# Transformer block: two attentions, pooling branch, gated merge, convolutional feed-forward

A Trainium2 kernel in raw Bass, and a series of changes to it. Each change is traced through the code, then its result is given.

The kernel normalises 512 tokens of width 1024, runs softmax attention, stick-breaking attention and a pooled branch, merges them under gates, adds the residual, and ends in a gated feed-forward block with a three-tap convolution. Most weights arrive as numbered units in two `w_raw` slots; the scalar engine copies each into `w_hi`, the vector engine (for unit 1 the GpSimd engine) puts the remainder into `w_lo`, and the tensor engine forms each product from three matmuls over these parts. Results build up in the eight banks of `ps`, from which the scalar and vector engines read. Counting semaphores order everything: `w_landed`, `hi_ready`, `lo_ready` and `unit_done` follow the units, while `x1_acc`, `x1_ready`, `x1_t_done`, `cin_ready` and `bank_done` follow the residual, transpose, convolution and output stages. The last down unit finishes the banks one by one, and the vector engine adds `x1` into `out_sb`, which is stored piece by piece.

## The inputs

The reference program's inputs, by name, type and shape:

~~~text
x: float32 [1, 512, 1024]
norm_mix: float32 [1, 1024]
w_in: float32 [1, 1024, 6656]
b_gate: float32 [1, 3072]
q_norm_a: float32 [1, 64]
k_norm_a: float32 [1, 64]
rel_bias_a: float32 [1, 8, 192]
w_pool: float32 [1, 4, 128, 128]
pool_scale: float32 [1, 512]
w_branch_a: float32 [1, 512, 1024]
w_branch_b: float32 [1, 512, 1024]
w_branch_c: float32 [1, 512, 1024]
w_out: float32 [1, 1024, 1024]
norm_ffn: float32 [1, 1024]
w_up: float32 [1, 1024, 5632]
conv_w: float32 [1, 3, 5632]
conv_b: float32 [1, 5632]
w_down: float32 [1, 2816, 1024]
~~~

## The kernel

This version passes the check below. Parts that the changes do not touch are left out, as marked.

~~~python
import concourse.bass as bass
from concourse import mybir
from contextlib import ExitStack
FP32 = mybir.dt.float32
F32R = mybir.dt.float32r
ACT = mybir.ActivationFunctionType
ALU = mybir.AluOpType
P = 128
S = 512
TT = S // P
D = 1024
KD = D // P
HD = 64
PAIRS = 4
WB = 512
KB = WB // P
FF = 2816
KF = FF // P
EPS = 1e-6
REL = 192
REL_ROW = 640
MASKED = -1e30
WINDOWS = (2, 4, 8, 16)
GROUPS = (3, 2, 1, 0)
UNIT = KD * P
Q_A, K_A, V_A, Q_B, K_B, V_B, U_C, GATE = 0, 4, 8, 12, 16, 20, 24, 28
N_QK0 = 0
N_VA = 2
N_VB = 6
N_SLOT = 10
N_MERGE = N_SLOT + 4 * 8 + 2
N_OUT = N_MERGE + 3 * KD
N_UP = N_OUT + KD
N_DOWN = N_UP + 2 * KF
N_END = N_DOWN + KF
S_OFF = (896, 1024, 512, 0)
T_OFF = (0, 512, 1024, 896)
SCORES = 1280
PROJ = (0, 1)
HEAD = (5, 2)
V_A_BANKS = (2, 3, 4, 5)
V_B_BANKS = (6, 7, 0, 1)
PAR_BANK = 6
MIX = 4
def build(nc, x, norm_mix, w_in, b_gate, q_norm_a, k_norm_a, rel_bias_a, w_pool, pool_scale,
          w_branch_a, w_branch_b, w_branch_c, w_out, norm_ffn, w_up, conv_w, conv_b, w_down, out):
    ctx = ExitStack()
    with ctx:
        def sb(name, shape, dt=FP32):
            return ctx.enter_context(nc.sbuf_tensor(name, shape, dt))
        def sem(name):
            return ctx.enter_context(nc.semaphore(name))
        def region(kb, *specs):
            with ExitStack() as scope:
                if kb:
                    scope.enter_context(nc.sbuf_tensor(f"below_{specs[0][0]}", [P, 256 * kb], FP32))
                return [scope.enter_context(nc.sbuf_tensor(n, s, d)) for n, s, d in specs]
# ... lines 58 to 80 left out
        def pcol(where, i):
            t, c = where
            return par[:, t, c + i:c + i + 1] if isinstance(i, int) else par[:, t, bass.ds(i + c, 1)]
# ... lines 84 to 119 left out
        ps = ctx.enter_context(nc.psum_tensor("ps", [P, 8, S], FP32))
        frow_dram = nc.dram_tensor("rel_bias_rows", (8, REL_ROW), FP32, kind="Internal").ap()
# ... lines 122 to 173 left out
        def r32(ap):
            return ap.bitcast(FP32)
        def own(h):
            return slice(HD * h, HD * h + HD)
        def segs():
            return [(qt, S_OFF[qt], P * (qt + 1)) for qt in (3, 2, 1, 0)]
        def seg2(qt):
            return S_OFF[qt] + (0, 1, 2, 3)[(3, 2, 0, 1).index(qt)]
# ... lines 182 to 188 left out
        wd_v = w_down[0].rearrange("(k p) (h c) -> p k h c", p=P, h=2)
        out_v = out[0].rearrange("(t p) (h d) -> p t h d", p=P, h=2)
        @block.sync
        def _(sp):
            for t in range(TT):
                sp.dma_start(x_in[:, t, :], xw[:, t, :]).then_inc(x_landed[t], 16)
                if t == 0:
                    sp.dma_start(g_row[:, :], norm_mix[0].rearrange("(k c) -> k c", c=P)).then_inc(gmix_landed, 16)
            def load(n, slot, halves):
                if not (isinstance(n, int) and n < 2):
                    sp.wait_ge(lo_ready, n - 1)
                for i, src in enumerate(halves):
                    k, c = src.shape[1], src.shape[-1]
                    dst = w_raw[:, slot, i * k * c:(i + 1) * k * c].rearrange("p (k c) -> p k c", k=k)
                    sp.dma_start(dst, src).then_inc(w_landed[slot], 16)
            def cols(n, slot, view, j):
                load(n, slot, [view[:, 0:4, j, :], view[:, 4:8, j, :]])
            def values(n0, c0):
                for u in range(4):
                    load(n0 + u, u % 2, [win_c[:, 2 * u + i:2 * u + i + 1, c0:c0 + WB] for i in range(2)])
            cols(N_QK0, 0, win_v, Q_A)
            cols(N_QK0 + 1, 1, win_v, K_A)
            sp.wait_ge(rows_zero, 1)
            for src, (t, c), n in ((conv_w[0, 0], CW0, 44), (conv_w[0, 1], CW1, 44), (b_gate[0], BG, 24),
                                   (norm_ffn[0], GF, 8), (conv_w[0, 2], CW2, 44),
                                   (conv_b[0], CB, 44), (pool_scale[0], PSC, 4)):
                sp.dma_start(rows[c:c + n, t, :], src.rearrange("(r c) -> r c", c=P)).then_inc(rows_landed, 16)
            for src, (t, c) in ((q_norm_a, GQ), (k_norm_a, GK)):
                for i in range(2):
                    sp.dma_start(rows[c:c + 1, t, i * HD:(i + 1) * HD], src[:, :]).then_inc(rows_landed, 16)
            sp.dma_start(frow[:, 1, 0:REL], rel_bias_a[0]).then_inc(rel_landed, 16)
            values(N_VA, V_A * P)
            values(N_VB, V_B * P)
            def slot(s, qj, kj):
                b = N_SLOT + 4 * s
                cols(b, 0, win_v, qj)
                cols(b + 1, 1, win_v, kj)
                cols(b + 2, 0, win_v, GATE + 2 * s)
                cols(b + 3, 1, win_v, GATE + 2 * s + 1)
            slot(0, Q_A + 1, K_A + 1)
            with sp.Fori(1, 3) as s:
                slot(s, s + (Q_A + 1), s + (K_A + 1))
            slot(3, Q_B, K_B)
            with sp.Fori(4, 7) as s:
                slot(s, s + (Q_B - 3), s + (K_B - 3))
            b = N_SLOT + 28
            for i, g in enumerate(GROUPS):
                cols(b + i, i % 2, win_v, U_C + g)
            sp.wait_ge(negmax_ready, 8 * TT)
            sp.dma_start(wp_raw[:, :, :], w_pool[0].rearrange("g c e -> c g e")).then_inc(wp_landed, 16)
            for i in range(2):
                cols(b + 4 + i, i, win_v, GATE + 14 + i)
            with sp.Fori(0, KD // 2) as mm:
                for i in range(2):
                    m = mm * 2 + i
# ... lines 244 to 246 left out
                    load(n + 2, i, [wc_v[:, 0:2, m, :], wc_v[:, 2:4, m, :]])
            sp.wait_ge(pl_ready, 4)
            sp.dma_start(x_re[:, :, :], xw).then_inc(xre_landed, 16)
            with sp.Fori(0, KD // 2) as kk:
                for i in range(2):
                    load(kk * 2 + (N_OUT + i), i, [wo_v[:, bass.ds(kk * 2 + i, 1), h, :] for h in range(2)])
            with sp.Fori(0, KF) as j:
                cols(j * 2 + N_UP, 0, wu_v, j)
                cols(j * 2 + (N_UP + 1), 1, wu_v, j + KF)
            with sp.Fori(0, KF // 2) as kk:
                for i in range(2):
                    load(kk * 2 + (N_DOWN + i), i, [wd_v[:, bass.ds(kk * 2 + i, 1), h, :] for h in range(2)])
            for b8 in range(7):
                sp.wait_ge(out_ready, b8 + 1)
                sp.dma_start(out_v[:, b8 // 2, b8 % 2, :], out_sb[:, b8, :]).then_inc(out_stored, 16)
            sp.wait_ge(out_ready, 8)
            sp.dma_start(out_v[:, TT - 1, 1, 0:S // 2], out_sb[:, 7, 0:S // 2]).then_inc(out_stored, 16)
            sp.wait_ge(out_stored, 9 * 16)
        @block.gpsimd
        def _(pool):
            pool.memset(rows[:, :, :], 0.0).then_inc(rows_zero, 1)
            pool.memset(ident[:, :], 0.0).then_inc(const_step, 1)
            pool.memset(r32(ones_all[:, :]), 1.0)
            pool.memset(eps[:, :], EPS)
            pool.memset(masked[:, 0, :], MASKED)
            pool.memset(masked[:, 1, :], 0.0)
            pool.memset(ident_b[:, :], 0.0)
            pool.memset(causal_b[:, :], 0.0).then_inc(const_step, 1)
            pool.wait_ge(const_step, 2)
# ... lines 276 to 282 left out
            pool.wait_ge(lo_ready, N_QK0 + 1)
            pool.tensor_tensor(w_lo[:, 1, :], w_raw[:, 1, :], r32(w_hi[:, 1, :]), ALU.subtract).then_inc(lo_ready, 1)
            pool.wait_ge(frow_ready, 3)
            pool.dma_start(frow_dram[:, :], frow[:, 0, :]).then_inc(frow_stored, 16)
            pool.wait_ge(frow_stored, 16)
            windows = bass.AP(frow_dram.tensor, 0, [[REL_ROW, 8], [1, P], [1, S]])
            def bias_load(hh, h):
                if not (isinstance(hh, int) and hh < 2):
                    pool.wait_ge(negmax_ready, hh * 4 - 4)
                pool.dma_start(bias_rev[:, h, :], windows[hh, :, :]).then_inc(bias_landed, 16)
                pool.wait_ge(bias_landed, hh * 16 + 16)
                pool.tensor_tensor(bias_rev[0:HD, h, 0:HD], masked[0:HD, 0, :], masked[0:HD, 1, :], ALU.add)\
                    .then_inc(bias_ready, 1)
            bias_load(0, 0)
            bias_load(1, 1)
            def newton_k(pair):
                pool.wait_ge(expq_done, pair * 2 + 2)
                pool.tensor_tensor(nt[:, 1, :], rn[:, 1, :], rn[:, 1, :], ALU.mult).then_inc(newton_step, 1)
                pool.wait_ge(newton_step, pair + 1)
                pool.tensor_tensor(nt[:, 1, :], nt[:, 1, :], sq[:, 1, :], ALU.mult).then_inc(rn_ready, 1)
            def o_split_lo(s, h):
                pool.wait_ge(o_hi_ready, s * 2 + h + 1)
                pool.tensor_tensor(o_lo[own(h), s, :], o_sum[own(h), h, :], r32(o_hi[own(h), s, :]), ALU.subtract)\
                    .then_inc(o_lo_ready, 1)
                pool.wait_ge(o_lo_ready, s * 2 + h + 1)
# ... lines 308 to 350 left out
        def _(act_e):
            a = act_e
            act = nc.scalar.activation
            def hi(n, slot):
                a.wait_ge(w_landed[slot], ((n // 2 + 1) * 32) if isinstance(n, int) else 0)
                if not (isinstance(n, int) and n < 2):
                    a.wait_ge(unit_done, n - 1)
                act(w_hi[:, slot, :], w_raw[:, slot, :], ACT.Copy).then_inc(hi_ready, 1)
            def hi_at(n, slot, half):
                a.wait_ge(w_landed[slot], half * 32 + 32)
                a.wait_ge(unit_done, n - 1)
                act(w_hi[:, slot, :], w_raw[:, slot, :], ACT.Copy).then_inc(hi_ready, 1)
            a.preload_act_table_set("natural_log_exp_and_others")
            a.wait_ge(const_ready, 1)
# ... lines 365 to 377 left out
            def after(n):
                hi(n + 2, n % 2)
            def proj_a(t, i, bank, used, prev):
                a.wait_ge(unit_done, used)
                if prev:
                    a.wait_ge(qk_lo_ready, t - 1)
                act(qk_raw[:, i, :], ps[:, bank, :], ACT.Copy).then_inc(proj_raw, 1)
                act(sq[:, i, :], ps[:, bank, :], ACT.Square).then_inc(proj_sq, 1)
# ... lines 386 to 396 left out
            def hat_hi(t, i):
                a.wait_ge(hat_ready, t + 1)
                act(qk_hi[:, i, :], qk_raw[:, i, :], ACT.Copy).then_inc(qk_hi_ready, 1)
# ... lines 400 to 431 left out
            def v_split_hi(s, v, pair):
                if not (isinstance(s, int) and s == 0):
                    a.wait_ge(pv_done, s * 2)
                for h in range(2):
                    last = act(v_st[:, h, :, own(h)], v[:, :, bass.ds(pair * P + h * HD, HD)], ACT.Copy)
                last.then_inc(v_hi_ready, 1)
            def pt_split_hi(s, h, first):
                a.wait_ge(t_done, s * 2 + h + 1)
                if not first:
                    a.wait_ge(pv_done, s * 2 + h)
                flat = ps[:, HEAD[h]:HEAD[h] + 3, :].rearrange("p b c -> p (b c)")[:, 0:SCORES]
                act(pt_hi[:, :], flat, ACT.Copy).then_inc(pt_hi_ready, 1)
            def o_part(s, h):
                a.wait_ge(pv_done, s * 2 + h + 1)
                if not (isinstance(s, int) and s == 0):
                    a.wait_ge(o_lo_ready, s * 2 + (h - 1))
                act(o_sum[own(1 - h), h, :], ps[own(1 - h), HEAD[h], :], ACT.Copy).then_inc(o_part_ready, 1)
            def o_split_hi(s, h):
                a.wait_ge(o_sum_ready, s * 2 + h + 1)
                act(o_hi[own(h), s, :], o_sum[own(h), h, :], ACT.Copy).then_inc(o_hi_ready, 1)
            def gate_store(g, bank, used):
                a.wait_ge(unit_done, used)
                dst = gates[:, g, :]
                act(dst, ps[:, bank, :], ACT.Identity, bias=pcol(BG, g)).then_inc(gate_stored, 1)
# ... lines 456 to 526 left out
            def u_store(i, bank):
                a.wait_ge(unit_done, b + i + 1)
                if i == 0:
                    a.wait_ge(u_init, 1)
                act(u_pad[:, GROUPS[i], 16:16 + S], ps[:, bank, :], ACT.Copy).then_inc(u_stored, 1)
# ... lines 532 to 541 left out
            def pl_hi_split(i):
                a.wait_ge(pl_ready, i + 1)
                if i >= 2:
                    a.wait_ge(mix_done, i - 1)
                act(pl_hi[:, i % 2, :], pl[:, :], ACT.Copy).then_inc(pl_hi_ready, 1)
            def oc_split_hi(i):
                a.wait_ge(mix_done, i + 1)
                g = GROUPS[i]
                act(oc_hi[:, g, :], ps[:, MIX + i, :], ACT.Copy, scale=pcol(PSC, g)).then_inc(oc_hi_ready, 1)
# ... lines 551 to 575 left out
                        g = gates[:, m + KD * br, :]
                        last = act(g, g, ACT.Sigmoid)
                    last.then_inc(sig_ab, 1)
                    hi_at(n + 2, i, h3 + ((N_MERGE + 3 * i + 2) // 2))
                    hi_at(n + 3, 1 - i, h3 + ((N_MERGE + 3 * i + 3) // 2))
                    a.wait_ge(unit_done, n + 2)
                    act(mg[:, 3, :], ps[:, 4 * i + 2, :], ACT.Sigmoid, bias=pcol(BG, m + 2 * KD)).then_inc(sig_c, 1)
                    hi_at(n + 4, i, h3 + ((N_MERGE + 3 * i + 4) // 2))
                    a.wait_ge(mg_ready, m + 1)
                    act(m_hi[:, m, :], mg[:, 0, :], ACT.Copy).then_inc(m_hi_ready, 1)
            a.preload_act_table_set("natural_log_exp_and_others")
            def x1_square(t):
                a.wait_ge(x1_ready, t + 1 if t < TT - 1 else TT + 1)
                act(sq_x1[:, :], x1[:, t, :], ACT.Square, accum_out=tok[:, 0, t:t + 1]).then_inc(x1_ssq, 1)
                a.wait_ge(x1_ssq, t + 1)
            for u in range(2, KD):
                hi(N_OUT + u, u % 2)
            hi(N_UP, 0)
            x1_square(0)
            x1_square(1)
            hi(N_UP + 1, 1)
            for k in range(KD):
                a.wait_ge(x1_t_done, k + 1)
                act(h_hi[:, k, :], ps[:, k, :], ACT.Copy, scale=pcol(GF, k)).then_inc(h2_hi, 1)
            x1_square(2)
            x1_square(3)
            act(tok[:, 2, :], tok[:, 0, :], ACT.Ln, scale=1.0 / D, bias=eps[:, :]).then_inc(x1_ln, 1)
            a.wait_ge(x1_ln, 1)
            act(tok[:, 3, :], tok[:, 2, :], ACT.Exp, scale=-0.5).then_inc(x1_exp, 1)
            a.preload_act_table(ACT.Sigmoid)
            hi(N_UP + 2, 0)
            a.wait_ge(r_in_psum, 1)
            act(r_ffn[:, :], ps[:, 4, :], ACT.Copy).then_inc(r_ready, 1)
            def up(jj, first):
                for i in range(2):
                    j = jj * 2 + i
                    n = jj * 4 + (N_UP + 2 * i)
                    for gv in range(2):
                        e = 2 * i + gv
                        if not (first and e in (0, 2)):
                            hi_at(n + gv + 2, gv, jj * 2 + (N_UP // 2 + i + 1))
                        a.wait_ge(cin_ready, jj * 4 + (e + 1))
                        if not first:
                            a.wait_ge(act_ready, jj * 2 + (i - 1))
                        act(conv_out[:, e, :], conv_in[:, e, 2:2 + S], ACT.Identity, scale=pcol(CW2, j + KF * gv),
                            bias=pcol(CB, j + KF * gv)).then_inc(tap_init, 1)
                    if first and i == 0:
                        hi(N_UP + 4, 0)
                    a.wait_ge(conv_done, jj * 4 + (2 * i + 1))
                    act(sg[:, i, :], conv_out[:, 2 * i, :], ACT.Sigmoid).then_inc(sg_ready, 1)
            def a_split(k, slot, first):
                a.wait_ge(act_ready, k + 1)
                if not first:
                    a.wait_ge(unit_done, k + (N_DOWN - 1))
                act(a_hi[:, slot, :], act_sb[:, k, :], ACT.Copy).then_inc(a_hi_ready, 1)
            up(0, True)
            with a.Fori(1, KF // 2 - 1) as jj:
                up(jj, False)
            a_split(0, 0, True)
            a_split(1, 1, True)
            up(KF // 2 - 1, False)
            with a.Fori(0, KF // 2 - 1) as kk:
                for i in range(2):
                    hi_at(kk * 2 + (N_DOWN + i + 2), i, kk + (N_DOWN // 2 + 1))
                    a_split(kk * 2 + (i + 2), i, False)
            a.wait_ge(out_ready, 9)
            a.dma_start(out_v[:, TT - 1, 1, S // 2:S], out_sb[:, 7, S // 2:S]).then_inc(out_stored, 16)
        @block.vector
        def _(d):
            v = nc.vector
            def lo(n, slot):
                d.wait_ge(hi_ready, n + 1)
                v.tensor_tensor(w_lo[:, slot, :], w_raw[:, slot, :], r32(w_hi[:, slot, :]), ALU.subtract)\
                    .then_inc(lo_ready, 1)
            v.memset(ones_heads[:, :], 0.0).then_inc(heads_step, 1)
            d.wait_ge(heads_step, 1)
            v.memset(ones_heads[0:HD, 0:HD], 1.0)
            v.memset(ones_heads[HD:P, HD:P], 1.0).then_inc(heads_step, 1)
            d.wait_ge(gmix_in_psum, 1)
# ... lines 655 to 672 left out
            d.wait_ge(rel_landed, 16)
            v.tensor_scalar(frow[:, 0, 64:64 + REL], frow[:, 1, 0:REL], 8.0, None, ALU.mult).then_inc(frow_ready, 1)
            d.wait_ge(frow_ready, 1)
            v.tensor_copy(frow[:, 0, 0:64], frow[:, 0, 64:65].to_broadcast([8, 64])).then_inc(frow_ready, 1)
            v.tensor_copy(frow[:, 0, 64 + REL:], frow[:, 0, 63 + REL:64 + REL].to_broadcast([8, REL_ROW - 64 - REL]))\
                .then_inc(frow_ready, 1)
            def newton_half_q(pair):
                d.wait_ge(expq_done, pair * 2 + 1)
                v.tensor_tensor(nt[:, 0, :], rn[:, 0, :], rn[:, 0, :], ALU.mult).then_inc(newton_q, 1)
                d.wait_ge(newton_q, pair * 2 + 1)
                v.tensor_tensor(nt[:, 0, :], nt[:, 0, :], sq[:, 0, :], ALU.mult).then_inc(newton_q, 1)
            def hat(pair, i):
                t = pair * 2 + i
                if i == 0:
                    d.wait_ge(newton_q, t + 2)
                else:
                    d.wait_ge(rn_ready, pair + 1)
                d.wait_ge(proj_raw, t + 1)
# ... lines 691 to 695 left out
            def hat_lo(t, i):
                d.wait_ge(qk_hi_ready, t + 1)
                v.tensor_tensor(qk_lo[:, i, :], qk_raw[:, i, :], r32(qk_hi[:, i, :]), ALU.subtract)\
                    .then_inc(qk_lo_ready, 1)
# ... lines 700 to 703 left out
            d.wait_ge(par_ready, 1)
            v.tensor_scalar(qk_gain[:, :], par[:, GQ[0], GQ[1]:GQ[1] + 2], -0.5, None, ALU.mult).then_inc(gain_ready, 1)
            d.wait_ge(gain_ready, 1)
            lo(N_VA + 1, 1)
# ... lines 708 to 719 left out
            def scores_of(h, c, n):
                return ps[:, HEAD[h]:HEAD[h] + 3, :].rearrange("p b c -> p (b c)")[:, c:c + n]
            def softmax_logits(s, h):
                for qt, c, n in segs():
                    v.tensor_tensor_reduce(out=pa[h][:, c:c + n], in0=scores_of(h, c, n), in1=bias_rev[:, h, n - 1::-1],
                                           scale=-0.125, scalar=-MASKED, op0=ALU.add, op1=ALU.min,
                                           accum_out=hstat[:, h, 0, qt:qt + 1]).then_inc(negmax_ready, 1)
            def softmax_scale(s, h):
                hh = s * 2 + h
                for i, (qt, c, n) in enumerate(segs()):
                    d.wait_ge(exp_done, hh * 4 + (i + 1))
                    v.reciprocal(hstat[:, h, 2, qt:qt + 1], hstat[:, h, 1, qt:qt + 1]).then_inc(recip_done, 1)
                    d.wait_ge(recip_done, hh * 4 + (i + 1))
                    last = v.tensor_scalar(pa[h][:, c:c + n], pa[h][:, c:c + n], hstat[:, h, 2, qt:qt + 1], None, ALU.mult)
                last.then_inc(p_ready, 1)
            def stick_scan(s, h):
                hh = s * 2 + h
                d.wait_ge(keep_done, hh - 7)
                d.wait_ge(p_ready, hh)
                for qt, c, n in segs():
                    e = seg2(qt)
                    last = v.tensor_tensor_scan(rev(suffix, e, n), rev(keep[h], c, n), rev(keep[h], c, n), 1.0,
                                                ALU.mult, ALU.bypass)
                last.then_inc(scan_done, 1)
            def stick_weights(s, h):
                hh = s * 2 + h
                d.wait_ge(scan_done, hh - 7)
                d.wait_ge(beta_done, hh - 7)
                for qt, c, n in segs():
                    e = seg2(qt)
                    last = v.tensor_tensor(pa[h][:, c:c + n], pa[h][:, c:c + n], suffix[:, e + 1:e + 1 + n], ALU.mult)
                last.then_inc(p_ready, 1)
            def rev(buf, c, n):
                return buf[:, c:c + n][:, ::-1]
            def v_split_lo(s, vv, pair):
                d.wait_ge(v_hi_ready, s + 1)
                for h in range(2):
                    last = v.tensor_tensor(v_st[:, h, :, own(1 - h)], vv[:, :, bass.ds(pair * P + h * HD, HD)],
                                           r32(v_st[:, h, :, own(h)]), ALU.subtract)
                last.then_inc(v_lo_ready, 1)
            def pt_split_lo(s, h):
                d.wait_ge(pt_hi_ready, s * 2 + h + 1)
                v.tensor_tensor(pt_lo[:, :], scores_of(h, 0, SCORES), r32(pt_hi[:, :]), ALU.subtract).then_inc(pt_lo_ready, 1)
            def o_sum_up(s, h):
                d.wait_ge(o_part_ready, s * 2 + h + 1)
                v.tensor_tensor(o_sum[own(h), h, :], ps[own(h), HEAD[h], :], o_sum[own(1 - h), h, :], ALU.add)\
                    .then_inc(o_sum_ready, 1)
            def raw_lo(t, i):
                d.wait_ge(qk_hi_ready, t + 1)
                v.tensor_tensor(qk_lo[:, i, :], ps[:, PROJ[i], :], r32(qk_hi[:, i, :]), ALU.subtract)\
                    .then_inc(qk_lo_ready, 1)
# ... lines 771 to 868 left out
            def pooled_lo(i):
                d.wait_ge(pl_hi_ready, i + 1)
                v.tensor_tensor(pl_lo[:, i % 2, :], pl[:, :], r32(pl_hi[:, i % 2, :]), ALU.subtract)\
                    .then_inc(pl_lo_ready, 1)
            def oc_split_lo(i):
                g = GROUPS[i]
                d.wait_ge(oc_hi_ready, i + 1)
                v.scalar_tensor_tensor(out=oc_lo[:, g, :], in0=ps[:, MIX + i, :], scalar=pcol(PSC, g),
                                       in1=r32(oc_hi[:, g, :]), op0=ALU.mult, op1=ALU.subtract).then_inc(oc_lo_ready, 1)
# ... lines 878 to 893 left out
            oc_split_lo(3)
            def merge(mm, i, first):
                m = mm * 2 + i
                n = mm * 6 + (N_MERGE + 3 * i)
# ... lines 898 to 923 left out
            for u in range(2, KD):
                lo(N_OUT + u, u % 2)
            lo(N_UP, 0)
            d.wait_ge(xre_landed, 16)
            for t in range(TT - 1):
                d.wait_ge(x1_acc, t + 1)
                v.tensor_tensor(x1[:, t, :].rearrange("p (h c) -> p h c", h=2), ps[:, 2 * t:2 * t + 2, :],
                                x_re[:, t, :].rearrange("p (h c) -> p h c", h=2), ALU.add).then_inc(x1_ready, 1)
            for h in range(2):
                c = slice(h * S, h * S + S)
                if h == 0:
                    d.wait_ge(x1_acc, TT)
                else:
                    d.wait_ge(unit_done, N_OUT + KD)
                v.tensor_tensor(x1[:, TT - 1, c], ps[:, 6 + h, :], x_re[:, TT - 1, c], ALU.add).then_inc(x1_ready, 1)
            lo(N_UP + 1, 1)
            for k in range(KD):
                d.wait_ge(h2_hi, k + 1)
                v.scalar_tensor_tensor(out=h_lo[:, k, :], in0=ps[:, k, :], scalar=pcol(GF, k), in1=r32(h_hi[:, k, :]),
                                       op0=ALU.mult, op1=ALU.subtract).then_inc(h2_lo, 1)
            ms, r, c, r1 = (tok[:, i, :] for i in (1, 3, 4, 5))
            d.wait_ge(x1_ssq, TT)
# ... lines 946 to 954 left out
            for t in range(TT):
                last = v.tensor_scalar(r_hi[:, t, :], ident[:, :], tok[:, 5, t:t + 1], None, ALU.mult)
            last.then_inc(ffn_step, 1)
            d.wait_ge(ffn_step, 5)
# ... lines 959 to 962 left out
            v.memset(conv_in[:, :, 0:2], 0.0).then_inc(cin_zero, 1)
            lo(N_UP + 2, 0)
            d.wait_ge(r_ready, 1)
            d.wait_ge(cin_zero, 1)
            def taps(jj, i, gv):
                j, e = jj * 2 + i, 2 * i + gv
                count = jj * 4 + (e + 1)
                d.wait_ge(tap_init, count)
                v.scalar_tensor_tensor(out=conv_out[:, e, :], in0=conv_in[:, e, 1:1 + S], scalar=pcol(CW1, j + KF * gv),
                                       in1=conv_out[:, e, :], op0=ALU.mult, op1=ALU.add).then_inc(tap1_done, 1)
                d.wait_ge(tap1_done, count)
                v.scalar_tensor_tensor(out=conv_out[:, e, :], in0=conv_in[:, e, 0:S], scalar=pcol(CW0, j + KF * gv),
                                       in1=conv_out[:, e, :], op0=ALU.mult, op1=ALU.add).then_inc(conv_done, 1)
            def conv_input(jj, i, gv):
                n, e = jj * 4 + (N_UP + 2 * i), 2 * i + gv
                d.wait_ge(unit_done, n + gv + 1)
                v.tensor_tensor(conv_in[:, e, 2:2 + S], ps[:, e, :], r_ffn[:, :], ALU.mult).then_inc(cin_ready, 1)
            def up(jj):
                for i in range(2):
                    n = jj * 4 + (N_UP + 2 * i)
                    for gv in range(2):
                        conv_input(jj, i, gv)
                        lo(n + gv + 2, gv)
                        taps(jj, i, gv)
            def up_first():
                conv_input(0, 0, 0)
                lo(N_UP + 3, 1)
                conv_input(0, 0, 1)
                taps(0, 0, 0)
                lo(N_UP + 4, 0)
                taps(0, 0, 1)
                conv_input(0, 1, 0)
                taps(0, 1, 0)
                conv_input(0, 1, 1)
                lo(N_UP + 5, 1)
                taps(0, 1, 1)
            def a_split(k, slot):
                d.wait_ge(a_hi_ready, k + 1)
                src = act_sb[:, k, :]
                v.tensor_tensor(a_lo[:, slot, :], src, r32(a_hi[:, slot, :]), ALU.subtract).then_inc(a_lo_ready, 1)
            up_first()
            with d.Fori(1, KF // 2 - 1) as jj:
                up(jj)
            a_split(0, 0)
            a_split(1, 1)
            up(KF // 2 - 1)
            with d.Fori(0, KF // 2 - 1) as kk:
                for i in range(2):
                    lo(kk * 2 + (N_DOWN + i + 2), i)
                    a_split(kk * 2 + (i + 2), i)
            for b8 in range(7):
                d.wait_ge(bank_done, b8 + 1)
                h = b8 % 2
                v.tensor_tensor(out_sb[:, b8, :], ps[:, b8, :], x1[:, b8 // 2, h * S:h * S + S], ALU.add)\
                    .then_inc(out_ready, 1)
            for q in range(2):
                o = slice(q * (S // 2), (q + 1) * (S // 2))
                if q == 0:
                    d.wait_ge(bank_done, 8)
                v.tensor_tensor(out_sb[:, 7, o], ps[:, 7, o], x1[:, TT - 1, S + q * (S // 2):S + (q + 1) * (S // 2)], ALU.add)\
                    .then_inc(out_ready, 1)
        @block.tensor
        def _(pe):
            mm3 = nc.tensor.matmul
            def product(dst, l_hi, l_lo, r_hi, r_lo, start, stop, **kw):
                mm3(dst, l_hi, r_lo, start=start, stop=False, **kw)
                mm3(dst, l_hi, r_hi, start=False, stop=False, **kw)
                return mm3(dst, l_lo, r_hi, start=False, stop=stop, **kw)
            def tile_of(n, slot, bank, channels_ready=None, midway=None, midway_at=KD // 2):
                pe.wait_ge(lo_ready, n + 1)
                for k in range(KD):
                    c = slice(k * P, k * P + P)
                    if channels_ready is not None:
                        pe.wait_ge(channels_ready, k + 1)
                    if midway is not None and k == midway_at:
                        midway()
                    last = product(ps[:, bank, :], w_hi[:, slot, c], w_lo[:, slot, c], h_hi[:, k, :], h_lo[:, k, :],
                                   k == 0, k == KD - 1)
                last.then_inc(unit_done, 1)
            pe.wait_ge(const_ready, 1)
            pe.wait_ge(gmix_landed, 16)
            nc.tensor.transpose(ps[:, 0, 0:KD], g_row[:, :], ident[0:KD, 0:KD]).then_inc(gmix_in_psum, 1)
            pe.wait_ge(gmix_ready, 1)
            for t in range(TT):
                pe.wait_ge(xs_ready, t + 1)
                for k in range(KD):
                    last = nc.tensor.transpose(ps[:, k, t * P:t * P + P], x_scaled[:, t, k * P:k * P + P], ident[:, :])
                    if t == TT - 1:
                        last.then_inc(xs_used, 1)
            tile_of(N_QK0, 0, PROJ[0], channels_ready=h_lo_ready)
            tile_of(N_QK0 + 1, 1, PROJ[1])
            pe.wait_ge(rows_landed, 11 * 16)
            for t in range(2):
                last = nc.tensor.transpose(ps[:, PAR_BANK, t * P:t * P + P], rows[:, t, :], ident[:, :])
            last.then_inc(par_in_psum, 1)
            def values(n0, banks, u):
                pe.wait_ge(lo_ready, n0 + u + 1)
                for kk in range(2):
                    k = 2 * u + kk
                    for t in range(TT):
                        c = slice(kk * WB, kk * WB + WB)
                        tk = slice(t * P, t * P + P)
                        last = product(ps[:, banks[t], :], h_hi[:, k, tk], h_lo[:, k, tk], w_hi[:, u % 2, c],
                                       w_lo[:, u % 2, c], k == 0, k == KD - 1)
                        if n0 == N_VB and k == KD - 1 and t == 1:
                            last.then_inc(v_b_half, 1)
                last.then_inc(unit_done, 1)
            def sumsq(t, i, bank):
                pe.wait_ge(proj_sq, t + 1)
                mm3(ps[:, bank, :], ones_heads[:, :], sq[:, i, :], start=True, stop=True).then_inc(ss_done, 1)
            values(N_VA, V_A_BANKS, 0)
            pe.wait_ge(par_ready, 1)
# ... lines 1075 to 1081 left out
            def scores(s, attn):
                flat = [ps[:, HEAD[h]:HEAD[h] + 3, :].rearrange("p b c -> p (b c)") for h in range(2)]
                masks = attn == "B"
                if masks:
                    for qt in (3, 2, 1, 0):
                        c = S_OFF[qt] + qt * P
                        for h in range(2):
                            mm3(flat[h][:, c:c + P], ident_b[:, :], causal_b[:, :], start=qt != 0, stop=False,
                                skip_group_check=True)
                for qt, c, n in segs():
                    q = slice(qt * P, qt * P + P)
                    for i, (a_q, a_k) in enumerate(((qk_hi, qk_lo), (qk_lo, qk_hi), (qk_hi, qk_hi))):
                        for h in range(2):
                            r = slice(HD * h, HD * h + HD)
                            last = mm3(flat[h][:, c:c + n], a_q[r, 0, q], a_k[r, 1, 0:n], start=i == 0 and not masks,
                                       stop=i == 2, skip_group_check=masks)
                last.then_inc(s_done, 1)
            def transposes(s, h):
# ... lines 1100 to 1150 left out
            def slot_b(s, proj):
# ... lines 1152 to 1160 left out
                def out_0_transposes_1():
                    output(s, 0)
                    transposes(s, 1)
                tile_of(b + 2, 0, PROJ[0], midway=out_0_transposes_1)
                if proj == "B":
                    pe.wait_ge(qk_lo_ready, s * 2 + 4)
                else:
                    pe.wait_ge(u_stored, 2)
                tile_of(b + 3, 1, PROJ[1], midway=lambda: output(s, 1))
            slot_a(0, "A")
            with pe.Fori(1, 3) as s:
# ... lines 1172 to 1177 left out
            def mix(i):
                g = GROUPS[i]
                pe.wait_ge(pl_lo_ready, i + 1)
                product(ps[:, MIX + i, :], wp_hi[:, g, :], wp_lo[:, g, :], pl_hi[:, i % 2, :], pl_lo[:, i % 2, :],
                        True, True).then_inc(mix_done, 1)
            pe.wait_ge(u_stored, 3)
            tile_of(b + 4, 0, PROJ[0])
            pe.wait_ge(wp_lo_ready, 1)
            pe.wait_ge(o_sum_ready, 16)
            mix(0)
            mix(1)
            pe.wait_ge(u_stored, 4)
            tile_of(b + 5, 1, PROJ[1])
            mix(2)
            mix(3)
            def merge(mm, i, first):
                m = mm * 2 + i
                n = mm * 6 + (N_MERGE + 3 * i)
                bank = 4 * i
                sl = (i, 1 - i, i)
                pe.wait_ge(lo_ready, n + 1)
                if not first:
                    pe.wait_ge(mg_ready, m - 1)
                for br in range(2):
                    if first and i == 0:
                        pe.wait_ge(o_lo_ready, 16)
                        pe.wait_ge(gate_stored, 2 * KD - 1 + br)
                    for k in range(KB):
                        c = slice((KB * br + k) * P, (KB * br + k) * P + P)
                        last = product(ps[:, bank + br, :], w_hi[:, sl[0], c], w_lo[:, sl[0], c],
                                       o_hi[:, KB * br + k, :], o_lo[:, KB * br + k, :], k == 0, k == KB - 1)
                last.then_inc(unit_done, 1)
                if first and i == 0:
                    pe.wait_ge(o_sum_ready, 16)
                tile_of(n + 1, sl[1], bank + 2)
                if first and i == 0:
                    pe.wait_ge(oc_lo_ready, 4)
                pe.wait_ge(lo_ready, n + 3)
                for k in range(KB):
                    c = slice(k * P, k * P + P)
                    last = product(ps[:, bank + 3, :], w_hi[:, sl[2], c], w_lo[:, sl[2], c], oc_hi[:, k, :],
                                   oc_lo[:, k, :], k == 0, k == KB - 1)
                last.then_inc(unit_done, 1)
            merge(0, 0, True)
            merge(0, 1, True)
            with pe.Fori(1, KD // 2) as mm:
                merge(mm, 0, False)
                merge(mm, 1, False)
            def out_unit(k, slot, first=False, last=False):
                pe.wait_ge(lo_ready, k + (N_OUT + 1))
                pe.wait_ge(m_lo_ready, k + 1)
                for b8 in range(8):
                    t, h = b8 // 2, b8 % 2
                    if first and b8 == 4:
                        pe.wait_ge(mg_ready, KD)
                    tk, c = slice(t * P, t * P + P), slice(h * S, h * S + S)
                    done = product(ps[:, b8, :], m_hi[:, k, tk], m_lo[:, k, tk], w_hi[:, slot, c], w_lo[:, slot, c],
                                   first, last)
                    if last and (h == 1 or t == TT - 1) and b8 < 7:
                        done.then_inc(x1_acc, 1)
                done.then_inc(unit_done, 1)
            pe.wait_ge(mg_ready, KD - 1)
            for k in range(KD):
                out_unit(k, k % 2, first=k == 0, last=k == KD - 1)
            def x1_transposes(t, k0, k1):
                for k in range(k0, k1):
                    last = nc.tensor.transpose(ps[:, k, t * P:t * P + P], x1[:, t, k * P:k * P + P], ident[:, :])
                return last
            pe.wait_ge(x1_ready, 2)
            x1_transposes(0, 0, 4)
            x1_transposes(1, 0, 4)
            pe.wait_ge(x1_ready, 3)
            x1_transposes(2, 0, 4)
            pe.wait_ge(x1_ready, 4)
            for k in range(4):
                x1_transposes(3, k, k + 1).then_inc(x1_t_done, 1)
            pe.wait_ge(x1_ready, 5)
            for k in range(4, KD):
                for t in range(TT):
                    last = x1_transposes(t, k, k + 1)
                last.then_inc(x1_t_done, 1)
            def spread_r():
                pe.wait_ge(diag_ready, 1)
                mm3(ps[:, 4, :], ones_all[:, :], r_lo[:, :, :], start=True, stop=False)
                mm3(ps[:, 4, :], ones_all[:, :], r_hi[:, :, :], start=False, stop=True).then_inc(r_in_psum, 1)
            def up(jj, first):
                for i in range(2):
                    for gv in range(2):
                        e = 2 * i + gv
                        if not first:
                            pe.wait_ge(cin_ready, jj * 4 + (e - 3))
                        tile_of(jj * 4 + (N_UP + e), gv, e, channels_ready=h2_lo if first and e == 0 else None,
                                midway=spread_r if first and e == 1 else None, midway_at=KD - 2)
            up(0, True)
            with pe.Fori(1, KF // 2) as jj:
                up(jj, False)
            def down(k, slot, start):
                pe.wait_ge(lo_ready, k + (N_DOWN + 1))
                pe.wait_ge(a_lo_ready, k + 1)
                for b8 in ((4, 5, 6, 7, 0, 1, 2, 3) if start else range(8)):
                    t, h = b8 // 2, b8 % 2
                    if start and b8 == 0:
                        pe.wait_ge(cin_ready, 2 * KF)
                    tk, c = slice(t * P, t * P + P), slice(h * S, h * S + S)
                    last = product(ps[:, b8, :], a_hi[:, slot, tk], a_lo[:, slot, tk], w_hi[:, slot, c],
                                   w_lo[:, slot, c], start, False)
                last.then_inc(unit_done, 1)
            down(0, 0, True)
            down(1, 1, False)
            with pe.Fori(1, KF // 2 - 1) as kk:
                down(kk * 2, 0, False)
                down(kk * 2 + 1, 1, False)
            down(KF - 2, 0, False)
            pe.wait_ge(lo_ready, N_END)
            pe.wait_ge(a_lo_ready, KF)
            for b8 in range(8):
                t, h = b8 // 2, b8 % 2
                tk, c = slice(t * P, t * P + P), slice(h * S, h * S + S)
                product(ps[:, b8, :], a_hi[:, 1, tk], a_lo[:, 1, tk], w_hi[:, 1, c], w_lo[:, 1, c], False, True)\
                    .then_inc(bank_done, 1)
_INS = ["x", "norm_mix", "w_in", "b_gate", "q_norm_a", "k_norm_a", "rel_bias_a", "w_pool", "pool_scale",
        "w_branch_a", "w_branch_b", "w_branch_c", "w_out", "norm_ffn", "w_up", "conv_w", "conv_b", "w_down"]
def kernel(**inputs):
    import numpy as _np
    import concourse.bacc as _bacc
    from concourse import mybir as _mybir
    from concourse.bass_utils import run_bass_kernel_spmd as _run
    nc = _bacc.Bacc("TRN2", target_bir_lowering=False, num_devices=1)
    arrays, args = {}, []
    for name in _INS:
        a = _np.ascontiguousarray(inputs[name])
        arrays[f"in_{name}_dram"] = a
        args.append(nc.dram_tensor(f"in_{name}_dram", a.shape, _mybir.dt.from_np(a.dtype), kind="ExternalInput").ap())
    args.append(nc.dram_tensor("out_0_dram", (1, S, D), _mybir.dt.float32, kind="ExternalOutput").ap())
    build(nc, *args)
    r = _run(nc, [arrays], core_ids=[0])
    return r.results[0]["out_0_dram"]
~~~

## The check

Each version is built for the chip and then run in the instruction-level simulator with its race detector on. The run must end, and the outputs must be finite and agree with the reference within bounds. A version can fail by a data race (a PSUM bank conflict among them), a semaphore race, a deadlock, NaN or inf, wrong values, a read of memory that it has not written, or a refusal by the build. The simulator fills memory that was never written with NaN and refuses most reads of bytes that still belong to an earlier tile.

## Change 1, to the kernel above

~~~diff
--- before.py
+++ after.py
@@ -585,7 +585,7 @@
                     act(m_hi[:, m, :], mg[:, 0, :], ACT.Copy).then_inc(m_hi_ready, 1)
             a.preload_act_table_set("natural_log_exp_and_others")
             def x1_square(t):
-                a.wait_ge(x1_ready, t + 1 if t < TT - 1 else TT + 1)
+                a.wait_ge(x1_ready, t + 1)
                 act(sq_x1[:, :], x1[:, t, :], ACT.Square, accum_out=tok[:, 0, t:t + 1]).then_inc(x1_ssq, 1)
                 a.wait_ge(x1_ssq, t + 1)
             for u in range(2, KD):
@@ -612,7 +612,7 @@
                     n = jj * 4 + (N_UP + 2 * i)
                     for gv in range(2):
                         e = 2 * i + gv
-                        if not (first and e in (0, 2)):
+                        if not (first and e == 0):
                             hi_at(n + gv + 2, gv, jj * 2 + (N_UP // 2 + i + 1))
                         a.wait_ge(cin_ready, jj * 4 + (e + 1))
                         if not first:
@@ -989,13 +989,11 @@
                 lo(N_UP + 3, 1)
                 conv_input(0, 0, 1)
                 taps(0, 0, 0)
-                lo(N_UP + 4, 0)
                 taps(0, 0, 1)
-                conv_input(0, 1, 0)
-                taps(0, 1, 0)
-                conv_input(0, 1, 1)
-                lo(N_UP + 5, 1)
-                taps(0, 1, 1)
+                for gv in range(2):
+                    conv_input(0, 1, gv)
+                    lo(N_UP + 4 + gv, gv)
+                    taps(0, 1, gv)
             def a_split(k, slot):
                 d.wait_ge(a_hi_ready, k + 1)
                 src = act_sb[:, k, :]
@@ -1034,7 +1032,7 @@
                     c = slice(k * P, k * P + P)
                     if channels_ready is not None:
                         pe.wait_ge(channels_ready, k + 1)
-                    if midway is not None and k == midway_at:
+                    if midway is not None and k == KD // 2:
                         midway()
                     last = product(ps[:, bank, :], w_hi[:, slot, c], w_lo[:, slot, c], h_hi[:, k, :], h_lo[:, k, :],
                                    k == 0, k == KD - 1)
@@ -1233,7 +1231,7 @@
                     tk, c = slice(t * P, t * P + P), slice(h * S, h * S + S)
                     done = product(ps[:, b8, :], m_hi[:, k, tk], m_lo[:, k, tk], w_hi[:, slot, c], w_lo[:, slot, c],
                                    first, last)
-                    if last and (h == 1 or t == TT - 1) and b8 < 7:
+                    if last and h == 1 and t < TT - 1:
                         done.then_inc(x1_acc, 1)
                 done.then_inc(unit_done, 1)
             pe.wait_ge(mg_ready, KD - 1)
~~~

The change lowers the `x1_square` wait for the last token tile, drops one `x1_acc` increment, reorders `up_first`, issues `hi_at` for `e == 2`, and fixes the `midway` point at `KD // 2`. Two things are to be checked: whether `x1_acc` reaches every count the vector engine waits for, and whether `x1_square(TT - 1)` starts only after both halves of that `x1` tile are written.

In the last `out_unit`, `last and h == 1 and t < TT - 1` holds for `b8` 1, 3 and 5, so `x1_acc` gets three increments. The vector engine waits for 1, 2 and 3 in its loop over `t`, and then `d.wait_ge(x1_acc, TT)` asks for 4. The count stays at 3, and `x1_ready` stays at 3 with it. The tensor engine stops at `pe.wait_ge(x1_ready, 4)`, before any `x1_t_done` increment, and the scalar engine stops at `a.wait_ge(x1_t_done, k + 1)` with `k` 0.

`x1_square(TT - 1)` asks for `x1_ready` 4, which the first half alone would bring. It follows eight `x1_t_done` waits, though, and the fifth increment stands behind `pe.wait_ge(x1_ready, 5)`, so both halves would be written. The scalar engine never gets there.

A second fault lies further on: `hi_at` for `e == 2` converts unit `N_UP + 4`, which `hi(N_UP + 4, 0)` has already converted, so `hi_ready` would run one ahead. Those lines come after the `x1_t_done` wait, so the three engines stand still first.

Verdict: it deadlocks.

Result: the version deadlocked.

~~~text
DeadlockException: Deadlock detected!
simulate(): machine quiescent with 63 timeline(s) still parked — deadlock:
  core 0 I-1474: parked on SemWait { wait: SyncWait { sync_type: semaphore, id: 195, ant_name: Some("x1_t_done"), wait_mode: sem_ge_imm, wait_value: Some(1), wait_reg: None }, receive_overhead_ns: 8 }
  core 0 I-1476: parked on DeviceAcquire { device: Engine { engine: Activation, component: WAIT_STAGE }, role: OTHER, parts: DeviceParts { mask: 65535, mode: 0 } }
  core 0 I-1478: parked on DeviceAcquire { device: Engine { engine: Activation, component: WAIT_STAGE }, role: OTHER, parts: DeviceParts { mask: 65535, mode: 0 } }
  core 0 I-1480: parked on DeviceAcquire { device: Engine { engine: Activation, component: WAIT_STAGE }, role: OTHER, parts: DeviceParts { mask: 65535, mode: 0 } }
[cut]
~~~

## Change 2, to the kernel above

~~~diff
--- before.py
+++ after.py
@@ -259,8 +259,10 @@
             for b8 in range(7):
                 sp.wait_ge(out_ready, b8 + 1)
                 sp.dma_start(out_v[:, b8 // 2, b8 % 2, :], out_sb[:, b8, :]).then_inc(out_stored, 16)
-            sp.wait_ge(out_ready, 8)
-            sp.dma_start(out_v[:, TT - 1, 1, 0:S // 2], out_sb[:, 7, 0:S // 2]).then_inc(out_stored, 16)
+            for q in range(2):
+                o = slice(q * (S // 2), (q + 1) * (S // 2))
+                sp.wait_ge(out_ready, 8 + q)
+                sp.dma_start(out_v[:, TT - 1, 1, o], out_sb[:, 7, o]).then_inc(out_stored, 16)
             sp.wait_ge(out_stored, 9 * 16)
         @block.gpsimd
         def _(pool):
@@ -638,8 +640,6 @@
                 for i in range(2):
                     hi_at(kk * 2 + (N_DOWN + i + 2), i, kk + (N_DOWN // 2 + 1))
                     a_split(kk * 2 + (i + 2), i, False)
-            a.wait_ge(out_ready, 9)
-            a.dma_start(out_v[:, TT - 1, 1, S // 2:S], out_sb[:, 7, S // 2:S]).then_inc(out_stored, 16)
         @block.vector
         def _(d):
             v = nc.vector
@@ -1017,8 +1017,7 @@
                     .then_inc(out_ready, 1)
             for q in range(2):
                 o = slice(q * (S // 2), (q + 1) * (S // 2))
-                if q == 0:
-                    d.wait_ge(bank_done, 8)
+                d.wait_ge(bank_done, 8 + q)
                 v.tensor_tensor(out_sb[:, 7, o], ps[:, 7, o], x1[:, TT - 1, S + q * (S // 2):S + (q + 1) * (S // 2)], ALU.add)\
                     .then_inc(out_ready, 1)
         @block.tensor
~~~

The change moves the store of the last half of `out_sb[:, 7, :]` from the scalar queue to the sync queue and gives each half's final add its own `bank_done` wait. Two things are to be checked: whether the nine stores still bring `out_stored` to `9 * 16`, and whether the tensor engine's increments bring `bank_done` to `8 + q` for both values of `q`.

The sync queue now issues seven full-bank stores and two half stores, each adding 16 to `out_stored`, so nine stores would give `9 * 16`. The ninth stands behind `sp.wait_ge(out_ready, 8 + q)` with `q` 1, which asks for 9. `out_ready` gets seven increments from the loop over `b8` and one from each half's add, so it reaches 9 only if the vector engine runs both halves.

The tensor engine's closing loop is `for b8 in range(8)`, with one `.then_inc(bank_done, 1)` for each whole-bank product. That is eight increments, and the block ends there. `d.wait_ge(bank_done, 8 + q)` asks for 8 at `q` 0, which the product into bank 7 brings, and for 9 at `q` 1, which no instruction brings.

The vector engine therefore adds the first half, takes `out_ready` to 8 and stops before the second half. The sync engine issues its eighth store and stops at `out_ready` 9. The ninth store is never issued, `out_stored` cannot pass `8 * 16`, and the kernel cannot end.

Verdict: it deadlocks.

Result: the version deadlocked.

~~~text
DeadlockException: Deadlock detected!
simulate(): machine quiescent with 6 timeline(s) still parked — deadlock:
  The program has branches, so an instruction said to be still to come may never run.
  Core 0: DVE is stuck at I-2798 (TensorTensor, kernel.py:1021): bank_done (Sem215) is 8 and must be >= 9. Everything found on this core that adds to it has run; PE I-5057 (Matmult, kernel.py:1029) is the last in program order.
  Core 0: SP is stuck at I-493 (DMACopy, kernel.py:265): out_ready (Sem216) is 8 and must be >= 9. DVE I-2798 (TensorTensor, kernel.py:1021) would add 1, but DVE is stuck at it.
  Core 0: PE is stuck at I-5066 (EventSemaphore, just after kernel.py:1029): barrier_Pool_Activation_PE_DVE_SP_release (Sem97) is 0 and must be >= 1. PL I-5073 (EventSemaphore) would add 4, but comes 1 instruction after I-5072, where PL is stuck.
[cut]
~~~

## Change 3, to the kernel above

~~~diff
--- before.py
+++ after.py
@@ -1247,12 +1247,13 @@
             x1_transposes(0, 0, 4)
             x1_transposes(1, 0, 4)
             pe.wait_ge(x1_ready, 3)
-            x1_transposes(2, 0, 4)
+            x1_transposes(0, 4, 6)
+            x1_transposes(1, 4, 6)
+            x1_transposes(2, 0, 6)
             pe.wait_ge(x1_ready, 4)
-            for k in range(4):
+            for k in range(6):
                 x1_transposes(3, k, k + 1).then_inc(x1_t_done, 1)
-            pe.wait_ge(x1_ready, 5)
-            for k in range(4, KD):
+            for k in range(6, KD):
                 for t in range(TT):
                     last = x1_transposes(t, k, k + 1)
                 last.then_inc(x1_t_done, 1)
@@ -1266,8 +1267,9 @@
                         e = 2 * i + gv
                         if not first:
                             pe.wait_ge(cin_ready, jj * 4 + (e - 3))
-                        tile_of(jj * 4 + (N_UP + e), gv, e, channels_ready=h2_lo if first and e == 0 else None,
-                                midway=spread_r if first and e == 1 else None, midway_at=KD - 2)
+                        tile_of(jj * 4 + (N_UP + e), gv, e, channels_ready=h2_lo if first and e == 0 else None)
+                        if first and e == 1:
+                            spread_r()
             up(0, True)
             with pe.Fori(1, KF // 2) as jj:
                 up(jj, False)
~~~

The change transposes channels 4 and 5 of `x1` in the earlier groups, removes the wait for `x1_ready` 5, and runs `spread_r` after the second up tile instead of inside it. Two things are to be checked: whether every `x1` column and PSUM bank that `x1_transposes` touches is ready under the remaining waits, and whether `ps[:, 4, :]` is free when `spread_r` writes it.

The vector engine adds `x1` tiles 0, 1 and 2 whole, taking `x1_ready` to 1, 2 and 3. Tile 3 comes in halves: columns 0 to 511 bring 4, and columns 512 to 1023, read from bank 7, bring 5. After `pe.wait_ge(x1_ready, 3)` the calls for tiles 0 to 2 read finished tiles, and banks 0 to 5 have already been read.

After `pe.wait_ge(x1_ready, 4)` the loop `for k in range(6)` calls `x1_transposes(3, k, k + 1)`. At `k` 4 it reads `x1[:, 3, 512:640]`, which belongs to the second half. No wait for 5 remains in front of it, so the transpose can read those columns while the add is still writing them. At `k` 7 there is a second fault: bank 7 is written while that same add may be reading it. The read at `k` 4 comes earlier in the tensor engine's program, so it is met first.

For `spread_r`, the tile with `e == 0` has waited for `h2_lo` 8, and each `h2_lo` follows its `h2_hi`. Both readers of `ps[:, 4, :]` have finished, and that bank is free.

Verdict: it fails with a data race.

Result: the version failed with a data race.

~~~text
RaceCondition: Single-core race (core 0)
READ(x1) without proper synchronization with prior op WRITE(x1) which is DVE instruction #472, but this READ is only synchronized with DVE instructions through #471.
Prior Instruction I-2524 : DVE TensorTensor wait:S[unit_done]>=76 out=[dt.float32@x1_set+3584:[[4096, 128], [1, 512]]] in=[dt.float32@ps_set+3584:[[4096, 128], [1, 512]], dt.float32@x_re_set+3584:[[4096, 128], [1, 512]]] op=AluOpType.add  update:S[x1_ready]++1
Current Instruction I-4634 :  PE Matmult out=[dt.float32@ps_set+2432:[[4096, 128], [1, 128]]] in=[dt.float32@ident_set:[[128, 128], [1, 128]], dt.float32@x1_set+3584:[[4096, 128], [1, 128]]] start_tensor_calc=True stop_tensor_calc=True is_transpose=True tile_size=(128, 128) tile_position=(0, 0)  update:S[x1_t_done]++1
~~~

## Change 4, to the kernel above

~~~diff
--- before.py
+++ after.py
@@ -259,8 +259,10 @@
             for b8 in range(7):
                 sp.wait_ge(out_ready, b8 + 1)
                 sp.dma_start(out_v[:, b8 // 2, b8 % 2, :], out_sb[:, b8, :]).then_inc(out_stored, 16)
-            sp.wait_ge(out_ready, 8)
-            sp.dma_start(out_v[:, TT - 1, 1, 0:S // 2], out_sb[:, 7, 0:S // 2]).then_inc(out_stored, 16)
+            for q in range(2):
+                o = slice(q * (S // 2), (q + 1) * (S // 2))
+                sp.wait_ge(out_ready, 8 + q)
+                sp.dma_start(out_v[:, TT - 1, 1, o], out_sb[:, 7, o]).then_inc(out_stored, 16)
             sp.wait_ge(out_stored, 9 * 16)
         @block.gpsimd
         def _(pool):
@@ -638,8 +640,6 @@
                 for i in range(2):
                     hi_at(kk * 2 + (N_DOWN + i + 2), i, kk + (N_DOWN // 2 + 1))
                     a_split(kk * 2 + (i + 2), i, False)
-            a.wait_ge(out_ready, 9)
-            a.dma_start(out_v[:, TT - 1, 1, S // 2:S], out_sb[:, 7, S // 2:S]).then_inc(out_stored, 16)
         @block.vector
         def _(d):
             v = nc.vector
@@ -1017,8 +1017,7 @@
                     .then_inc(out_ready, 1)
             for q in range(2):
                 o = slice(q * (S // 2), (q + 1) * (S // 2))
-                if q == 0:
-                    d.wait_ge(bank_done, 8)
+                d.wait_ge(bank_done, 8 + q)
                 v.tensor_tensor(out_sb[:, 7, o], ps[:, 7, o], x1[:, TT - 1, S + q * (S // 2):S + (q + 1) * (S // 2)], ALU.add)\
                     .then_inc(out_ready, 1)
         @block.tensor
@@ -1293,8 +1292,13 @@
             for b8 in range(8):
                 t, h = b8 // 2, b8 % 2
                 tk, c = slice(t * P, t * P + P), slice(h * S, h * S + S)
-                product(ps[:, b8, :], a_hi[:, 1, tk], a_lo[:, 1, tk], w_hi[:, 1, c], w_lo[:, 1, c], False, True)\
-                    .then_inc(bank_done, 1)
+                if b8 < 7:
+                    product(ps[:, b8, :], a_hi[:, 1, tk], a_lo[:, 1, tk], w_hi[:, 1, c], w_lo[:, 1, c], False, True)\
+                        .then_inc(bank_done, 1)
+            for q in range(2):
+                c, o = slice(S + q * (S // 2), S + (q + 1) * (S // 2)), slice(q * (S // 2), (q + 1) * (S // 2))
+                product(ps[:, 7, o], a_hi[:, 1, tk], a_lo[:, 1, tk], w_hi[:, 1, c], w_lo[:, 1, c], False, q == 1,
+                        skip_group_check=True).then_inc(bank_done, 1)
 _INS = ["x", "norm_mix", "w_in", "b_gate", "q_norm_a", "k_norm_a", "rel_bias_a", "w_pool", "pool_scale",
         "w_branch_a", "w_branch_b", "w_branch_c", "w_out", "norm_ffn", "w_up", "conv_w", "conv_b", "w_down"]
 def kernel(**inputs):
~~~

The change splits the last product into `ps[:, 7, :]` into two column halves, each incrementing `bank_done`, and moves the final half store to the sync queue. Two things are to be checked: whether `bank_done` counts match the waits for `8 + q` with both column halves covered, and whether the vector engine may read the first half of bank 7 while the second half's matmuls are outstanding.

The closing loop increments `bank_done` for `b8` 0 to 6, seven times, and the loop over `q` adds two, so the count reaches 9. The vector engine's waits are 1 to 7, then 8 and 9. The slices `o` are columns 0 to 255 and 256 to 511 of bank 7, with `c` covering the matching weight columns, and `tk` still holds the slice for `t` 3 from the last pass of the loop. The counts match and both halves are covered.

At `bank_done` 8 the first half's three matmuls have completed, and the vector engine reads `ps[:, 7, o]` for `q` 0 on all 128 partitions. The tensor engine has no wait between the two halves, so its three matmuls into columns 256 to 511 of bank 7 may be writing during that read. The Trainium skill's page "PSUM — Partial Sum Buffer" states that a TensorE write and a VectorE read on one bank and quadrant collide even at disjoint columns, raising an error and corrupting the read. Nothing orders the first add against the second half's writes, so the two engines race on bank 7.

Verdict: it fails with a data race.

Result: the version failed with a data race.

~~~text
PsumBankConflict: PSUM bank conflict (core 0): DVE READ(ps) and the earlier PE WRITE(ps) both use PSUM bank 7, partitions 0-31, and nothing orders them: the earlier instruction is PE instruction #3916 and engine DVE is only synchronized with PE instructions through #3913. Two engines may not access one 2048-byte PSUM bank within the same 32-partition quadrant at the same time, reads included and whether or not their bytes overlap (here partitions 0-127 on PE and 0-127 on DVE): the bank is one single-ported RAM per partition and the hardware does not arbitrate. On trn2 the NEFF runs to completion and NRT reports TRAINIUM_NC_ERROR_TYPE_PSUM_COLLISION (NRT_EXEC_COMPLETED_WITH_ERR, code 1004), a colliding read can return corrupted data and a colliding Activation or DVE write is mostly dropped; measured for every pairing of a PE write, an Activation read or write and a DVE read or write in one block, clean across quadrants and across banks. Order the two with a semaphore wait, or put them on different banks. (neuron-cc's scheduler fences such pairs, in a pass concourse does not run; Tile serializes the accesses to each PSUM bank.)
[cut]
~~~
